# A change to a kernel

A Trainium2 kernel in raw Bass. Each change is traced through the code before it is run; then its result is given, and at the end why.

## The inputs

From the reference program:

~~~python
D_MODEL = 1024
BATCH = 1
SEQ = 512
DEPTH = 1
DEC_BATCH = 8
DEC_SEQ = 16
PAST_LEN = 256
CHUNK = 64
D_A = 512
A_GROUPS = 4
A_GROUP_DIM = D_A // A_GROUPS
GMLP_CHUNK = 128
D_B = 512
B_HEADS = 8
B_HEAD_DIM = D_B // B_HEADS
CONV_WIDTH = 4
LRU_C = 8.0
D_IN = 2 * D_A + 2 * D_B
D_MIX = D_A + D_B
PEER_HEADS = 8
N_KEYS = 128
N_EXPERTS = N_KEYS * N_KEYS
D_KEY = 256
D_HALF = D_KEY // 2
PEER_TOPK = 16
PEER_BLOCK = 128
EPS = 1e-6
kernel_name = "hybrid_gmlp_rglru_peer_stream_step"
_drawn_inputs = setup_inputs
def setup_inputs(seed: int = 0) -> dict:
    key = jax.random.key(seed)
    ks = jax.random.split(key, 32)
    f32 = jnp.float32
    nrm = lambda k, shape, s: jax.random.normal(k, shape, f32) * s
    gain = lambda k, shape: 1.0 + 0.01 * jax.random.normal(k, shape, f32)
    a0 = jax.random.uniform(ks[13], (DEPTH, D_B), f32, 0.9, 0.999) ** (1.0 / LRU_C)
    lam = jnp.log(a0) - jnp.log1p(-a0)
    return {
        "x_prompt": jax.random.normal(ks[0], (BATCH, SEQ, D_MODEL), f32),
        "x_sample": jax.random.normal(ks[1], (DEC_BATCH, DEC_SEQ, D_MODEL), f32),
        "state_conv": jax.random.normal(ks[2], (DEPTH, DEC_BATCH, CONV_WIDTH - 1, D_B), f32),
        "state_lru": 0.5 * jax.random.normal(ks[3], (DEPTH, DEC_BATCH, D_B), f32),
        "g_mix": gain(ks[4], (DEPTH, D_MODEL)),
        "w_in": nrm(ks[5], (DEPTH, D_MODEL, D_IN), D_MODEL ** -0.5),
        "g_v": gain(ks[6], (DEPTH, D_A)),
        "w_s": nrm(ks[7], (DEPTH, A_GROUPS, GMLP_CHUNK, GMLP_CHUNK), GMLP_CHUNK ** -0.5),
        "b_s": 1.0 + 0.1 * jax.random.normal(ks[8], (DEPTH, A_GROUPS, GMLP_CHUNK), f32),
        "conv_w": nrm(ks[9], (DEPTH, CONV_WIDTH, D_B), CONV_WIDTH ** -0.5),
        "conv_b": nrm(ks[10], (DEPTH, D_B), 0.02),
        "w_a": nrm(ks[11], (DEPTH, B_HEADS, B_HEAD_DIM, B_HEAD_DIM), B_HEAD_DIM ** -0.5),
        "b_a": nrm(ks[12], (DEPTH, D_B), 0.02),
        "w_i": nrm(ks[14], (DEPTH, B_HEADS, B_HEAD_DIM, B_HEAD_DIM), B_HEAD_DIM ** -0.5),
        "b_i": nrm(ks[15], (DEPTH, D_B), 0.02),
        "lam": lam,
        "g_out_a": gain(ks[16], (DEPTH, D_A)),
        "g_out_b": gain(ks[17], (DEPTH, D_B)),
        "w_out": nrm(ks[18], (DEPTH, D_MIX, D_MODEL), D_MIX ** -0.5),
        "g_ffn": gain(ks[19], (DEPTH, D_MODEL)),
        "w_q": nrm(ks[20], (DEPTH, D_MODEL, PEER_HEADS * D_KEY), D_MODEL ** -0.5),
        "k_sub1": nrm(ks[21], (DEPTH, N_KEYS, D_HALF), D_HALF ** -0.5),
        "k_sub2": nrm(ks[22], (DEPTH, N_KEYS, D_HALF), D_HALF ** -0.5),
        "u_tab": nrm(ks[23], (DEPTH, N_EXPERTS, D_MODEL), D_MODEL ** -0.5),
        "v_tab": nrm(ks[24], (DEPTH, N_EXPERTS, D_MODEL), PEER_HEADS ** -0.5),
        "g_final": gain(ks[25], (D_MODEL,)),
    }
def setup_inputs(seed=0):
    import zlib
    import numpy as np
    out = dict(_drawn_inputs(seed))
    spreads = {}
    factors = {'g_mix': 10.779,
     'g_v': 30.24,
     'b_a': 7.835,
     'b_i': 6.561,
     'g_out_a': 30.649,
     'g_out_b': 31.888,
     'g_ffn': 25.224,
     'g_final': 174.883,
     'conv_b': 3.157}
    for name, (base, spread) in spreads.items():
        noise = np.random.default_rng([zlib.crc32(name.encode()), seed]).standard_normal(out[name].shape)
        drawn = base * np.exp(spread * noise) if base else spread * noise
        out[name] = __import__('jax').numpy.asarray(drawn.astype(out[name].dtype))
    for name, factor in factors.items():
        out[name] = (out[name] * factor).astype(out[name].dtype)
    return out
~~~

## The kernel

This version passes the check below. Parts that the changes do not touch are left out, as marked.

~~~python
from contextlib import ExitStack
import concourse.bass as bass
from concourse import mybir
F32 = mybir.dt.float32
I32 = mybir.dt.int32
U32 = mybir.dt.uint32
ALU = mybir.AluOpType
ACT = mybir.ActivationFunctionType
AX_X = mybir.AxisListType.X
P = 128
D = 1024
DC = D // P
# ... lines 13 to 21 left out
TOPK = 16
SLOTS = HEADS * TOPK
CANDS = TOPK + (TOPK - 1) * 8
PAIRS = SLOTS // 2
RING = 6
# ... lines 27 to 33 left out
FRONTS = [(0,), (1, 2), (3, 4)]
FRONT_OF = {t: f for f, ts in enumerate(FRONTS) for t in ts}
ROUNDS = [4, 8, 8]
ROUND_BASE = [0, 4, 12, 20]
OUT_BASE = [0, 2, 6, 10]
X_PLACE = [0, 1, 2, 3, 0]
IDX_PLACE = [0, 2, 3, 0, 1]
SPARSE = [0, 3, 4]
DENSE = (1, 2)
DTOK = len(DENSE) * P
BLOCKS = 64
VRING = 5
# ... lines 46 to 52 stand in the diff
def out_bank(f, h, j):
    return 2 * h if f == 0 else 2 * (1 - j)
STEPS = 33
XB, GATE, VV, UU, OUT0, OUT1, WQ0 = 0, 1, 2, 3, 4, 5, 6
PIECES = 10
PIECE_START = {4: XB, 6: GATE, 10: VV, 13: UU, 20: OUT0, 24: OUT1}
PIECE_END = {5: XB, 7: GATE, 11: VV, 14: UU, 23: OUT0, 25: OUT1}
def rounds_steps(f):
    return 5 * (ROUNDS[f] - 1) + 10
def weave():
# ... lines 63 to 70 stand in the diff
        put.append((1.2 * s, ("dot", s)))
        put.append((1.2 * s + 1.21, ("mix", s)))
    for x in range(10, rounds_steps(0)):
        put.append((4.05 * (x - 10), ("II", 0, x)))
    for p in range(4, STEPS):
        put.append((1.06 + 2.2 * (p - 4), ("I", 1, p)))
    for x in range(rounds_steps(1)):
        put.append((64.07 + 1.1 * x if x < 10 else 75.07 + 3.4 * (x - 10), ("II", 1, x)))
    b, u = 77.0, 0
    for i in range(SLOTS // 2):
        put.append((b, ("dot", SLOTS // 2 + i)))
        put.append((b + 1.11, ("mix", SLOTS // 2 + i)))
        b += 1.2
        for _ in range(2 if i < 48 or i % 2 else 0):
            put.append((b, ("udot", u)))
# ... lines 86 to 88 left out
    put.append((b + 2.02, ("take", 0)))
    put.append((b + 4.02, ("norm", 0)))
    while u < SLOTS:
        put.append((b, ("udot", u)))
        b += 0.6
        u += 1
    put.append((b, ("adopt", 2)))
    for p in range(STEPS):
        put.append((b + 4.03 + 1.5 * p, ("I", 2, p)))
    for r in range(HEADS):
        for part in range(3):
            put.append((b + 55.04 + 0.9 * (3 * r + part), ("Q", r, part)))
    for x in range(4, 10):
        put.append((b + 58.08 + 2.6 * (x - 4), ("II", 2, x)))
    while u < DTOK:
        b += 0.6
        put.append((b, ("udot", u)))
        u += 1
    b += 1.0
    for x in range(10, rounds_steps(2)):
        r, k = divmod(x - 10, 5)
        put.append((b - 3 + 16 * r + 2.7 * k + 0.07, ("II", 2, x)))
    put.append((b + 0.01, ("prep",)))
    put.append((b + 0.02, ("adopt", 3)))
    s = SLOTS
    for h in range(2):
        for n in range(64):
            put.append((b + 0.1 + n, ("dot", s + n)))
            put.append((b + 1.11 + n, ("mix", s + n)))
        for n in range(BATCHES):
            put.append((b + 1.5 + 1.9 * n, ("hot", h, n)))
            put.append((b + 3.55 + 1.9 * n, ("fill", h, n)))
        b += 64
        for n in range(64):
            put.append((b + 0.1 + 1.5 * n, ("dot", s + 64 + n)))
            put.append((b + 1.61 + 1.5 * n, ("mix", s + 64 + n)))
        for n in range(BLOCKS):
            put.append((b + 0.7 + 1.5 * n, ("block", h, n)))
        b += 96
        s += SLOTS
        if h == 0:
            put.append((b + 0.05, ("adopt", 4)))
# ... lines 131 to 141 stand in the diff
def by_vector(s):
    t, k = divmod(s, SLOTS)
    if t == 0:
        return k < SLOTS // 2 and k % 2 == 1
    return k >= SLOTS // 2 or (t == 2 and k % 5 in (1, 3))
WHOLE = len(SPARSE) * SLOTS
# ... lines 148 to 150 left out
def ring_places():
    place, lay, begun, at = {}, {}, {}, 0
    for g in GATHERS:
        n = 2 if g[0] == "whole" else 1
        assert at % n == 0
        begun[at] = begun.get(at, 0) + 1
        place[g] = (at, begun[at], lay.get(at + n - 1))
        for h in range(at, at + n):
            lay[h] = g
        at = (at + n) % (2 * RING)
    return place
PLACE = ring_places()
def piece_edges():
    first, done = [], {}
    for item in ORDER:
        if item[0] == "I":
            _, f, p = item
            if p in PIECE_START:
                first.append((f, PIECE_START[p]))
            if p in PIECE_END:
                done[f, PIECE_END[p]] = len(done) + 1
        if item[0] == "II" and item[1] < 2:
            _, f, x = item
            per = ROUNDS[f] // 4
            for r in range(ROUNDS[f]):
                if x == 5 * r and r % per == 0:
                    first.append((f, WQ0 + r // per))
                if x == 5 * r + 1 and r % per == per - 1:
                    done[f, WQ0 + r // per] = len(done) + 1
        if item[0] == "Q":
            _, r, part = item
            if part == 0 and r % 2 == 0:
                first.append((2, WQ0 + r // 2))
            if part == 1 and r % 2 == 1:
                done[2, WQ0 + r // 2] = len(done) + 1
    return first, done
# ... lines 187 to 204 left out
class Steps:
    def __init__(self, eng, own, held):
        self.eng, self.own, self.held = eng, own, held
        self.count, self.last = 0, None
    def after(self):
        if self.last is not None:
            self.eng.wait_ge(*self.last)
# ... lines 212 to 214 left out
    def step(self, ins):
        self.count += 1
        ins.then_inc(self.own, 1)
        self.last = (self.own, self.count)
        return self.last
    def gives(self, ins, sem, value):
        ins.then_inc(sem, 1)
        self.last = (sem, value)
        return self.last
def hybrid_layer(nc, x_all, cols, conv_state, lru_state, w_in, w_out, w_q, ws_t, w_a, w_i, keys_t, rows, experts,
                 y_all, v_rows, state_sample, state_prompt):
    with ExitStack() as ctx:
        def sb(name, shape, dt=F32):
            return ctx.enter_context(nc.sbuf_tensor(name, [P] + shape, dt))
        def sem(name):
            return ctx.enter_context(nc.semaphore(name))
# ... lines 231 to 236 left out
        h2T = part(14336, 2048).rearrange("p (c t) -> p c t", c=DC)
# ... lines 238 to 253 left out
        qT = sb("qT", [3 * DTOK])
# ... lines 255 to 261 left out
        keys = sb("keys", [2, P])
# ... lines 263 to 265 left out
        iota = sb("iota", [P])
# ... lines 267 to 279 left out
        vals = sb("vals", [2, 2, TOPK])
        idx8 = sb("idx8", [2, 2, TOPK], U32)
        best = sb("best", [2, TOPK])
        sel = sb("sel", [2, TOPK], U32)
        selu = sb("selu", [2, 2, TOPK], U32)
        row8 = sb("row8", [2, 2, TOPK], U32)
        tagged = sb("tagged", [4, TOPK])
        e12 = sb("e12", [2, 2, TOPK])
# ... lines 288 to 291 left out
        idc = sb("idc", [4, SLOTS], I32)
# ... lines 293 to 299 left out
        cand = pick[:, 0:2 * CANDS].rearrange("p (h k) -> p h k", h=2)
        left = pick[:, 512:512 + 2 * CANDS].rearrange("p (h k) -> p h k", h=2)
        eqm = pick[:].rearrange("p (k a) -> p k a", a=TOPK)
        ws_s = pick[:, 0:GROUPS * P].rearrange("p (g n) -> p g n", g=GROUPS)
        accY = ctx.enter_context(nc.psum_tensor("accY", [P, 2, 512], F32))
        pb = ctx.enter_context(nc.psum_tensor("pb", [P, 4, 512], F32))
        pq = ctx.enter_context(nc.psum_tensor("pq", [P, 512], F32))
        psc = ctx.enter_context(nc.psum_tensor("psc", [P, 512], F32))
        pflat = pb[:].rearrange("p a b -> p (a b)")
        par_in = sem("par_in")
        rows_in = sem("rows_in")
# ... lines 311 to 321 left out
        dve_step = sem("dve_step")
# ... lines 323 to 342 left out
        growth_done = sem("growth_done")
        root_done = sem("root_done")
        yb_done = sem("yb_done")
        ybsq_done = sem("ybsq_done")
        ybT_done = sem("ybT_done")
        ssqb_done = sem("ssqb_done")
# ... lines 349 to 354 stand in the diff
        best_done = sem("best_done")
        soft_done = sem("soft_done")
        idx_ready = sem("idx_ready")
        h2_ready = sem("h2_ready")
        gat = [sem(f"gathered{r}") for r in range(2 * RING)]
        udots = sem("udots")
# ... lines 361 to 407 left out
        def width(f):
            return P * len(FRONTS[f])
# ... lines 410 to 439 left out
        def half(g):
            at = PLACE[g][0]
            return ring[:, at // 2, at % 2 * D:at % 2 * D + D]
        @block.sync
        def _(sp):
# ... lines 445 to 450 left out
            for n, (f, k) in enumerate(FIRST_USE):
                b, _, free = BUFFER[f, k]
                if free:
# ... lines 454 to 458 left out
                    else:
                        sp.wait_ge(q_done, ROUND_BASE[old] + (j - WQ0 + 1) * ROUNDS[old] // 4)
# ... lines 461 to 482 left out
        def _(pool):
# ... lines 484 to 488 left out
            nc.gpsimd.iota(ids[:, 0:P], [[1, P]], 0, 0).then_inc(pool_set, 1)
# ... lines 490 to 498 left out
            pool.dma_start(g_ffn[:], rows[0:1, 0:D].to_broadcast([P, D])).then_inc(rows_in, 16)
            pool.dma_start(keys[:], keys_t).then_inc(rows_in, 16)
            pool.dma_start(g_fin[:], rows[0:1, D:2 * D].to_broadcast([P, D])).then_inc(rows_in, 16)
            pool.dma_start(ws[:], ws_t).then_inc(wsp_in, 16)
            for spatial, loaded, count in ((ws_s, ws_in, 16 * NB), (ws[:], wsp_in, 16)):
                pool.wait_ge(loaded, count)
                nc.gpsimd.affine_select(out=spatial, in_=spatial, compare_op=ALU.is_ge, fill=0.0, base=0,
                                        pattern=[[0, GROUPS], [1, P]], channel_multiplier=-1).then_inc(pool_set, 1)
            for g in GATHERS:
                kind, s = g
                at, _, lay = PLACE[g]
# ... lines 510 to 517 stand in the diff
                    pool.sem_inc(pool_held, 1)
                index = bass.IndirectOffsetOnAxis(ap=idc[:, IDX_PLACE[t], k:k + 1], axis=0)
                if kind == "whole":
                    nc.gpsimd.indirect_dma_start(ring[:, at // 2], None, experts, index).then_inc(gat[at], 16)
                else:
                    nc.gpsimd.indirect_dma_start(half(g), None, halves, index).then_inc(gat[at], 16)
        @block.vector
        def _(v):
# ... lines 526 to 528 left out
            V.tensor_scalar(lt[:, 0], col("lam", 0, HC), -1.0, None, ALU.mult).then_inc(dve_set, 1)
# ... lines 530 to 532 left out
            V.tensor_scalar(lt[:, 3], lt[:, 2], 2.0, None, ALU.add).then_inc(dve_set, 1)
# ... lines 534 to 536 left out
            V.tensor_tensor(lt[:, 5], lt[:, 4], lt[:, 2], ALU.mult).then_inc(dve_set, 1)
            v.wait_ge(dve_set, 5)
            V.tensor_tensor(lt[:, 3], lt[:, 5], lt[:, 5], ALU.mult).then_inc(dve_set, 1)
            v.wait_ge(dve_set, 6)
            V.tensor_scalar(lt[:, 4], lt[:, 3], 1.0 / 17.0, None, ALU.mult).then_inc(dve_set, 1)
            done = 7
            for k in (15, 13, 11, 9, 7, 5, 3):
                v.wait_ge(dve_set, done)
                V.scalar_tensor_tensor(out=lt[:, 4], in0=lt[:, 4], scalar=1.0 / k, in1=lt[:, 3], op0=ALU.add,
                                       op1=ALU.mult).then_inc(dve_set, 1)
                done += 1
            v.wait_ge(dve_set, done)
            V.scalar_tensor_tensor(out=lt[:, 4], in0=lt[:, 4], scalar=1.0, in1=lt[:, 5], op0=ALU.add,
                                   op1=ALU.mult).then_inc(dve_set, 1)
            V.tensor_scalar(lt[:, 0], col("lam", 0, HC), 0.0, LRU_C, ALU.min, ALU.mult).then_inc(dve_set, 1)
            done += 2
            v.wait_ge(dve_set, done)
            V.scalar_tensor_tensor(out=lamc[:], in0=lt[:, 4], scalar=-2.0 * LRU_C, in1=lt[:, 0], op0=ALU.mult,
                                   op1=ALU.add).then_inc(dve_set, 1)
            v.wait_ge(pool_set, 3)
            V.tensor_copy(iota[:], ids[:, 0:P]).then_inc(dve_set, 1)
            v.wait_ge(dve_set, done + 2)
            conv = [None] * HC
            def front(f, p):
                ts = FRONTS[f]
                nt, w = len(ts), width(f)
# ... lines 563 to 569 left out
                if p == 3:
                    v.wait_ge(turned, 3 * f + 1)
                    per = 512 // w
# ... lines 573 to 648 left out
                if p == 18:
                    st.after()
                    if f == 0:
                        st.step(V.tensor_copy(last_s[:, :, NB * HIST:], by_seg(th(f))[:, :, :, NT - 1]))
                        st.after()
                        st.gives(V.memset(carry[:, :, 0:1], 0.0), st_ready, 1)
                    else:
                        st.step(V.tensor_copy(carry[:, :, 0:1], chan(flatB, f)[:, :, w - 1:w]))
                        st.after()
                        st.gives(V.tensor_copy(last_p[:, :, HIST:HIST + 1], carry[:, :, 0:1]), st_ready, f + 1)
                    st.after()
                    st.gives(V.tensor_tensor(th(f), th(f), gate[:, 0:HC * w], ALU.mult), yb_done, f + 1)
                if p == 22:
                    v.wait_ge(squares, NORMS * f + 7)
                    st.step(V.reciprocal(rs[:, 2:4, 0:nt], rms[:, 2:4, 0:nt]))
                for n, at in enumerate((23, 24, 25, 26)):
                    h, j = divmod(n, 2)
                    if p == at and j < nt:
                        v.wait_ge(out_done, OUT_BASE[f] + h * nt + j + 1)
                        c = slice(h * 512, h * 512 + 512)
                        x = xt[:, X_PLACE[ts[j]], c]
                        st.after()
                        b = out_bank(f, h, j)
                        st.step(V.scalar_tensor_tensor(out=x, in0=pb[:, b], scalar=rs[:, 2, j:j + 1], in1=x,
                                                       op0=ALU.mult, op1=ALU.add))
                        st.after()
                        ins = V.scalar_tensor_tensor(out=x, in0=pb[:, b + 1], scalar=rs[:, 3, j:j + 1], in1=x,
                                                     op0=ALU.mult, op1=ALU.add)
                        st.gives(ins, added, OUT_BASE[f] + h * nt + j + 1)
                if p == 28:
                    if f == 0:
                        v.wait_ge(rows_in, 48)
                    v.wait_ge(squares, NORMS * f + 9)
                    st.step(V.reciprocal(rs_ffn[:, ts[0]:ts[0] + nt], rms[:, 4, 0:nt]))
                    st.after()
                    for j in js:
                        ins = V.scalar_tensor_tensor(out=tmpA[:, j], in0=xt[:, X_PLACE[ts[j]]],
                                                     scalar=rs_ffn[:, ts[j]:ts[j] + 1], in1=g_ffn[:], op0=ALU.mult,
                                                     op1=ALU.mult)
                    st.gives(ins, h2_done, f + 1)
                if p == 30:
                    v.wait_ge(turned, 3 * f + 3)
                    if f:
                        v.wait_ge(q_done, ROUND_BASE[f])
                    per = 512 // w
                    for b in range(nt, 2 * nt):
                        ins = V.tensor_copy(h2T[:, b * per:(b + 1) * per, 0:w],
                                            pb[:, b].rearrange("p (c t) -> p c t", c=per))
                    ins.then_inc(hTv_done, 1)
# ... lines 698 to 703 stand in the diff
                        best_keys(at - 5)
                    if at == 7:
                        best_sums()
                    if at == 8:
                        next_sums(f, r)
                    if at == 9:
                        pick_numbers(f, r)
                        weights(f, r)
# ... lines 712 to 725 stand in the diff
                srcs = [psc[:, (2 * h + e) * P:(2 * h + e + 1) * P] for e in range(2)]
                lefts = [srow[:, e] for e in range(2)]
# ... lines 728 to 775 stand in the diff
                if f == 1:
# ... lines 777 to 783 stand in the diff
                st.after()
                st.step(V.tensor_tensor(by_unit(gc, f, r), gexp[:], gsum[:, 1].unsqueeze(2).to_broadcast(
                    [P, 2, TOPK]), ALU.mult))
            def dot(s):
                g = "whole", s
                if s % SLOTS == 0:
                    v.wait_ge(h2_ready, H2_TILES.index(SPARSE[s // SLOTS]) + 1)
# ... lines 791 to 793 left out
                V.tensor_tensor_reduce(out=half(g), in0=half(g), in1=h2[:], scale=1.0, scalar=0.0, op0=ALU.mult,
                                       op1=ALU.add, accum_out=zt[:, s % 8:s % 8 + 1]).then_inc(dots, 1)
            def dot_u(u):
# ... lines 797 to 803 left out
                V.tensor_tensor_reduce(out=half(g), in0=half(g), in1=h, scale=1.0, scalar=0.0, op0=ALU.mult,
                                       op1=ALU.add, accum_out=zd[:, u:u + 1]).then_inc(udots, 1)
            def add_v(s):
# ... lines 807 to 811 left out
                V.scalar_tensor_tensor(out=x, in0=ring[:, PLACE["whole", s][0] // 2, D:2 * D],
                                       scalar=coef[:, s % 8:s % 8 + 1], in1=x, op0=ALU.mult, op1=ALU.add
                                       ).then_inc(vadds, 1)
            def adopt(t):
# ... lines 816 to 822 left out
                V.scalar_tensor_tensor(out=h2[:], in0=xt[:, X_PLACE[t]], scalar=rs_ffn[:, t:t + 1], in1=g_ffn[:],
                                       op0=ALU.mult, op1=ALU.mult).then_inc(h2_ready, 1)
            def prepare():
                both = idc[:, 2:4].rearrange("p j k -> p (j k)")
# ... lines 827 to 831 left out
                V.tensor_scalar(ids[:], both, 1, P - 1, ALU.logical_shift_right, ALU.bitwise_and).then_inc(prep_step, 1)
# ... lines 833 to 851 left out
            def flush(h):
# ... lines 853 to 859 left out
            def take(t):
# ... lines 861 to 864 left out
                V.tensor_tensor(x, x, accY[:].rearrange("p a b -> p (a b)"), ALU.add).then_inc(y_taken, 1)
            def norm(t):
# ... lines 867 to 871 left out
                V.scalar_tensor_tensor(out=x, in0=x, scalar=yrms[:, n, 2:3], in1=g_fin[:], op0=ALU.mult,
                                       op1=ALU.mult).then_inc(y_ready, 1)
# ... lines 874 to 898 left out
        def _(a):
            A = nc.scalar
# ... lines 901 to 907 left out
            a.dma_start(g_v[:], rows[0:1, 2 * D:2 * D + DH].to_broadcast([P, DH])).then_inc(gv_in, 16)
            a.wait_ge(eps_set, 1)
            a.wait_ge(dve_set, 2)
            A.activation(lt[:, 2], lt[:, 1], ACT.Exp).then_inc(act_set, 1)
            def mean_root(f, k, srcs, outs, j, width):
# ... lines 913 to 916 left out
                A.activation(rms[:, j, 0:len(srcs)], ssq[:, j, 0:len(srcs)], ACT.Sqrt, bias=eps[:, 0:1],
                             scale=1.0 / width).then_inc(squares, 1)
            def front(f, p):
# ... lines 920 to 983 left out
                if p == (10 if f == 0 else 13):
# ... lines 985 to 991 left out
                    A.activation(r_t(f), a_t(f), ACT.Square).then_inc(decay_done, 1)
# ... lines 993 to 997 left out
                if p == 14:
                    a.wait_ge(growth_done, f + 1)
                    A.activation(th(f), th(f), ACT.Sqrt, scale=-1.0).then_inc(root_done, 1)
# ... lines 1001 to 1003 left out
                if p == 18:
# ... lines 1005 to 1007 left out
                    for c in range(HC):
                        o = 512 * BANK[f]["ya"] + c * w
                        ins = A.activation(vflat[:, c * w:(c + 1) * w], pflat[:, o:o + w], ACT.Copy,
                                           scale=col("g_a", c))
                    ins.then_inc(yaT_done, 1)
                if p == 19:
                    a.wait_ge(yb_done, f + 1)
                    A.activation(r_t(f), th(f), ACT.Square).then_inc(ybsq_done, 1)
                    for m in range(HC):
                        c = slice(m * w, (m + 1) * w)
                        ins = A.activation(xc[:, c], th(f)[:, c], ACT.Copy, scale=col("g_b", m))
                    ins.then_inc(ybT_done, 1)
                if p == 22:
                    a.wait_ge(ssqb_done, f + 1)
                    A.activation(rms[:, 3, 0:nt], pb[:, BANK[f]["ssq"], 0:nt], ACT.Sqrt, bias=eps[:, 0:1], scale=1.0 / DH
# ... lines 1023 to 1026 left out
                if p == 30:
                    a.wait_ge(turned, 3 * f + 3)
                    if f:
                        a.wait_ge(q_done, ROUND_BASE[f])
                    per = 512 // w
                    for b in range(nt):
                        ins = A.activation(h2T[:, b * per:(b + 1) * per, 0:w],
                                           pb[:, b].rearrange("p (c t) -> p c t", c=per), ACT.Copy)
# ... lines 1035 to 1037 left out
                    a.dma_start(v_rows, vg[:, 0]).then_inc(v_out, 16)
                if p == 23 and f == 0:
                    a.wait_ge(st_ready, 1)
                    a.dma_start(state_sample, last_s[:].rearrange("p m s -> p (m s)")).then_inc(st_out, 16)
                if p == 23 and f == 2:
                    a.wait_ge(st_ready, 3)
                    a.dma_start(state_prompt, last_p[:].rearrange("p m s -> p (m s)")).then_inc(st_out, 16)
# ... lines 1045 to 1054 stand in the diff
                        for h in range(2):
                            ins = A.activation(gexp[:, h], best[:, h], ACT.Exp, bias=nmax[:, h:h + 1],
                                               accum_out=gsum[:, 0, h:h + 1])
                        ins.then_inc(soft_done, 1)
            def keep_q(r):
                n = ROUND_BASE[2] + r
                a.wait_ge(q_done, n + 1)
                A.activation(qall[:, r], pq[:], ACT.Copy).then_inc(qT_done, 1)
            def gelu(s):
                a.wait_ge(dots, s + 1)
                e, k = s % 8, s % SLOTS
                A.activation(ge[:, e:e + 1], zt[:, e:e + 1], ACT.Gelu_apprx_tanh).then_inc(egelu, 1)
# ... lines 1067 to 1069 left out
                A.activation(coef[:, e:e + 1], ge[:, e:e + 1], ACT.Copy,
                             scale=gc[:, IDX_PLACE[SPARSE[s // SLOTS]], k:k + 1]).then_inc(coefs, 1)
                if not by_vector(s):
# ... lines 1073 to 1076 left out
                    A.activation(diag[:, (n - 1) % DIAGS], ident[:], ACT.Copy, scale=coef[:, e:e + 1]
                                 ).then_inc(diags, 1)
            def prepare():
                a.wait_ge(udots, DTOK)
                A.activation(zd[:], zd[:], ACT.Gelu_apprx_tanh).then_inc(zd_done, 1)
                a.wait_ge(prep_turned, 1)
                A.activation(qT[:, 0:512], pb[:, 0], ACT.Copy)
                A.activation(qT[:, 512:768], pb[:, 1, 0:256], ACT.Copy).then_inc(idT_done, 1)
            def scale_hot(h, n):
                k = BATCHES * h + n
                a.wait_ge(hot_done, k + 1)
                for i in range(BATCH):
                    ins = A.activation(hot1[:, k % 2, i], hot1[:, k % 2, i], ACT.Copy,
                                       scale=idT[:, 2, n * BATCH + i:n * BATCH + i + 1])
                ins.then_inc(hot_scaled, 1)
            def keep(h, n):
                k = BATCHES * h + n
                a.wait_ge(filled, k + 1)
                A.activation(cm[:, :, n * BATCH:(n + 1) * BATCH], pb[:, k % 4].rearrange("p (k i) -> p i k", k=BATCH),
                             ACT.Copy).then_inc(kept, 1)
            def square_y(t):
                n = LAST.index(t)
                a.wait_ge(y_taken, n + 1)
                A.activation(junk[:], xt[:, X_PLACE[t]], ACT.Square, accum_out=yrms[:, n, 0:1]).then_inc(y_sq, 1)
# ... lines 1101 to 1103 left out
            def store_y(t):
                a.wait_ge(y_ready, LAST.index(t) + 1)
# ... lines 1106 to 1134 left out
        def _(t):
            T = nc.tensor
# ... lines 1137 to 1146 left out
            def by_channel(f, k, bank, half):
                w = width(f)
                wt = piece(f, k)
# ... lines 1150 to 1156 left out
            def by_token(f, k, j):
                wt = piece(f, k)
# ... lines 1159 to 1164 left out
            def out_a(f, h, j):
                wt = piece(f, OUT0 + h)
# ... lines 1167 to 1170 left out
            def out_b(f, h, j):
                wt = piece_place(f, OUT0 + h)
# ... lines 1173 to 1177 left out
            def front(f, p):
                ts = FRONTS[f]
                nt, w = len(ts), width(f)
                if p == 2:
# ... lines 1182 to 1184 left out
                    turn(tmpA, 0, DC, w).then_inc(turned, 1)
# ... lines 1186 to 1232 left out
                if p == 21:
                    t.wait_ge(ybsq_done, f + 1)
                    for j in range(nt):
                        for c in range(HC):
                            ins = T.matmul(pb[:, BANK[f]["ssq"], j:j + 1],
# ... lines 1238 to 1254 left out
                if p == 29:
                    t.wait_ge(h2_done, f + 1)
                    t.wait_ge(added, OUT_BASE[f] + 2 * nt)
                    turn(tmpA, 0, DC, w).then_inc(turned, 1)
            def queries(f, r, first):
                w = width(f)
                per = 4 // len(FRONTS[f])
                heads = ROUNDS[f] // 4
                n = ROUND_BASE[f] + r
                if r == 0 and first:
                    t.wait_ge(hTa_done, 2 * f + 2)
                    t.wait_ge(hTv_done, 2 * f + 2)
                wt = piece(f, WQ0 + r // heads)
                if n and first:
                    t.wait_ge(qT_done, n)
                for q in range(0, per // 2) if first else range(per // 2, per):
                    o = (r % heads * per + q) * P
                    for c in range(DC):
                        ins = T.matmul(pq[:, q * w:(q + 1) * w], wt[:, c, o:o + P], h2T[:, c, 0:w], start=c == 0,
# ... lines 1274 to 1283 stand in the diff
                        q = qall[:, r] if f == 2 else qT
# ... lines 1285 to 1297 stand in the diff
                t.wait_ge(hTa_done, 6)
                t.wait_ge(hTv_done, 6)
                for q in range(6):
                    ins = T.transpose(pflat[:, q * P:(q + 1) * P], h2[:, q * P:(q + 1) * P], ident[:])
                ins.then_inc(prep_turned, 1)
            def fill(h, n):
# ... lines 1304 to 1311 left out
                for i in range(BATCH):
                    ins = T.matmul(pb[:, k % 4, i * BLOCKS:(i + 1) * BLOCKS], hot2[:, k % 2, i], hot1[:, k % 2, i],
                                   start=True, stop=True)
                ins.then_inc(filled, 1)
            def add_block(h, i):
# ... lines 1317 to 1320 left out
                for j in range(2):
                    for k in range(2):
                        ins = T.matmul(pb[:, 2 * j + k], cm[:, i, j * P:(j + 1) * P],
                                       vring[:, n % VRING, k * 512:(k + 1) * 512], start=i == 0, stop=i == BLOCKS - 1)
                ins.then_inc(blocks, 1)
            def weigh(s):
# ... lines 1327 to 1329 left out
                first = k == 0
                final = not any(not by_vector(o) for o in range(s + 1, s - k + SLOTS))
                if first and s:
# ... lines 1333 to 1335 left out
                for j in range(2):
                    ins = T.matmul(accY[:, j], diag[:, (n - 1) % DIAGS], ring[:, place, D + j * 512:D + (j + 1) * 512],
                                   start=first, stop=final)
                ins.then_inc(vdone, 1)
            for item in ORDER:
                if item[0] == "I":
# ... lines 1342 to 1400 left out
~~~

## The check

Each version is built for the chip and then run in the instruction-level simulator with its race detector on. The run must end, and the outputs must be finite and agree with the reference within bounds. A version can fail by a data race, a semaphore race, a deadlock, NaN or inf, wrong values, a read of memory that it has not written, or a refusal by the build. The simulator fills memory that was never written with NaN and refuses most reads of bytes that still belong to an earlier tile.

## Change 1, to the kernel above

~~~diff
--- before.py
+++ after.py
@@ -46,7 +46,7 @@
 BATCH = 8
 BATCHES = DTOK // BATCH
 H2_TILES = [0, 2, 3, 4]
-LAST = [0, 3, 1, 2, 4]
+LAST = [0, 3, 4, 1, 2]
 BANK = [dict(xb=0, gate=2, r=1, i=3, v=0, u=2, spat=1, ya=3, ssq=3),
         dict(xb=0, gate=2, r=0, i=0, v=2, u=0, spat=2, ya=0, ssq=1),
         dict(xb=0, gate=2, r=0, i=0, v=2, u=0, spat=2, ya=0, ssq=1)]
@@ -63,8 +63,8 @@
     order = [("I", 0, p) for p in range(STEPS)]
     for x in range(10):
         order.append(("II", 0, x))
-        if x < 4:
-            order.append(("I", 1, x))
+        if x in (0, 1, 4, 5):
+            order.append(("I", 1, (0, 1, 4, 5).index(x)))
     order.append(("adopt", 0))
     put = []
     for s in range(SLOTS // 2):
@@ -131,11 +131,11 @@
             put.append((b + 0.4, ("take", 3)))
             put.append((b + 1.3, ("flush", 0)))
             put.append((b + 5.02, ("norm", 3)))
-    put.append((b + 2.0, ("flush", 1)))
-    put.append((b + 2.1, ("take", 4)))
-    put.append((b + 2.2, ("norm", 1)))
-    put.append((b + 2.3, ("norm", 2)))
-    put.append((b + 2.4, ("norm", 4)))
+    put.append((b + 2.0, ("take", 4)))
+    put.append((b + 2.1, ("norm", 4)))
+    put.append((b + 2.2, ("flush", 1)))
+    put.append((b + 2.3, ("norm", 1)))
+    put.append((b + 2.4, ("norm", 2)))
     put.sort(key=lambda e: e[0])
     return order + [item for _, item in put]
 ORDER = weave()
@@ -349,6 +349,9 @@
         out_done = sem("out_done")
         added = sem("added")
         h2_done = sem("h2_done")
+        q_first = sem("q_first")
+        qT_first = sem("qT_first")
+        sc_first = sem("sc_first")
         q_done = sem("q_done")
         qT_done = sem("qT_done")
         sc_done = sem("sc_done")
@@ -510,8 +513,9 @@
                 t, k = SPARSE[s // SLOTS] if kind == "whole" else DENSE[s // SLOTS], s % SLOTS
                 f = FRONT_OF[t]
                 per = SLOTS // ROUNDS[f]
-                if k % per == 0:
-                    pool.wait_ge(idx_ready, ROUND_BASE[f] + k // per + 1)
+                if k % per == 0 or (f == 0 and k == TOPK):
+                    first = f == 0 and k == 0
+                    pool.wait_ge(idx_ready, 1 if first else ROUND_BASE[f] + k // per + 2)
                     pool.sem_inc(pool_held, 1)
                 if lay:
                     freed(pool, lay)
@@ -698,6 +702,12 @@
             def retrieve(f, x):
                 for r in range(ROUNDS[f]):
                     at = x - 5 * r
+                    if f == 0 and r == 0:
+                        if at in (5, 6):
+                            one_head(at - 5)
+                        if at == 9:
+                            weights(0, 0)
+                        continue
                     if at == 5:
                         v.wait_ge(sc_done, ROUND_BASE[f] + r + 1)
                     if at in (5, 6):
@@ -712,14 +722,14 @@
             def top_eight(t, srcs, outs, idxs, lefts, after):
                 o = slice(8 * t, 8 * t + 8)
                 made = []
-                for e in range(2):
+                for e in range(len(srcs)):
                     st.need(after[e])
                     made.append(st.step(V.max(outs[e][:, o], srcs[e])))
-                for e in range(2):
+                for e in range(len(srcs)):
                     st.need(made[e])
                     made[e] = st.step(V.max_index(idxs[e][:, o], outs[e][:, o], srcs[e]))
                 if t == 0:
-                    for e in range(2):
+                    for e in range(len(srcs)):
                         made[e] = st.step(V.match_replace(lefts[e], outs[e][:, o], srcs[e], LOWEST))
                 return made
             def best_keys(h):
@@ -728,48 +738,80 @@
                 outs, idxs = [vals[:, h, e] for e in range(2)], [idx8[:, h, e] for e in range(2)]
                 made = top_eight(0, srcs, outs, idxs, lefts, [st.last, st.last])
                 top_eight(1, lefts, outs, idxs, None, made)
-            def best_sums():
+            def sums(hs):
+                n = hs.stop - hs.start
                 st.after()
-                st.step(V.tensor_tensor(cand[:, :, 0:TOPK], vals[:, :, 0, 0].unsqueeze(2).to_broadcast([P, 2, TOPK]),
-                                        vals[:, :, 1], ALU.add))
+                st.step(V.tensor_tensor(cand[:, hs, 0:TOPK], vals[:, hs, 0, 0].unsqueeze(2).to_broadcast([P, n, TOPK]),
+                                        vals[:, hs, 1], ALU.add))
                 made = st.step(V.tensor_tensor(
-                    cand[:, :, TOPK:].rearrange("p h (a b) -> p h a b", b=8),
-                    vals[:, :, 0, 1:].unsqueeze(3).to_broadcast([P, 2, TOPK - 1, 8]),
-                    vals[:, :, 1, 0:8].unsqueeze(2).to_broadcast([P, 2, TOPK - 1, 8]), ALU.add))
-                made = [made, made]
-                top_eight(0, [cand[:, 0], cand[:, 1]], [best[:, 0], best[:, 1]], [sel[:, 0], sel[:, 1]],
-                          [left[:, 0], left[:, 1]], made)
-            def next_sums(f, r):
-                top_eight(1, [left[:, 0], left[:, 1]], [best[:, 0], best[:, 1]], [sel[:, 0], sel[:, 1]], None,
-                          [st.last, st.last])
+                    cand[:, hs, TOPK:].rearrange("p h (a b) -> p h a b", b=8),
+                    vals[:, hs, 0, 1:].unsqueeze(3).to_broadcast([P, n, TOPK - 1, 8]),
+                    vals[:, hs, 1, 0:8].unsqueeze(2).to_broadcast([P, n, TOPK - 1, 8]), ALU.add))
+                us = range(hs.start, hs.stop)
+                top_eight(0, [cand[:, u] for u in us], [best[:, u] for u in us], [sel[:, u] for u in us],
+                          [left[:, u] for u in us], [made] * n)
+            def next_eight(hs):
+                us = range(hs.start, hs.stop)
+                top_eight(1, [left[:, u] for u in us], [best[:, u] for u in us], [sel[:, u] for u in us], None,
+                          [st.last] * len(us))
+            def differences(hs):
+                n = hs.stop - hs.start
+                qs = slice(2 * hs.start, 2 * hs.stop)
+                ks = slice(2 * TOPK * hs.start, 2 * TOPK * hs.stop)
+                st.step(V.tensor_scalar(row8[:, hs, 0], sel[:, hs], 0xF8, 5, ALU.bitwise_and, ALU.logical_shift_left))
+                st.step(V.tensor_scalar(row8[:, hs, 1], sel[:, hs], 7, 8, ALU.bitwise_and, ALU.logical_shift_left))
+                st.step(V.scalar_tensor_tensor(out=tagged[:, qs], in0=iota[:, 0:TOPK].unsqueeze(1).to_broadcast(
+                    [P, 2 * n, TOPK]), scalar=256.0, in1=idx8[:, hs].rearrange("p h e a -> p (h e) a"), op0=ALU.mult,
+                    op1=ALU.add))
+                st.after()
+                st.step(V.tensor_scalar(selu[:, hs, 0], row8[:, hs, 0], 256.0, 256.0, ALU.max, ALU.subtract))
+                st.step(V.tensor_scalar(selu[:, hs, 1], row8[:, hs, 0], 256.0, 2048.0, ALU.is_equal, ALU.mult))
+                st.after()
+                st.step(V.tensor_tensor(selu[:, hs, 1], selu[:, hs, 1], row8[:, hs, 1], ALU.bitwise_or))
+                st.after()
+                st.step(V.tensor_tensor(eqm[:, ks].rearrange("p (q k) a -> p q k a", q=2 * n),
+                                        tagged[:, qs].unsqueeze(2).to_broadcast([P, 2 * n, TOPK, TOPK]),
+                                        selu[:, hs].rearrange("p h e k -> p (h e) k").unsqueeze(3).to_broadcast(
+                                            [P, 2 * n, TOPK, TOPK]), ALU.subtract))
+            def numbers(hs):
+                ks = slice(2 * TOPK * hs.start, 2 * TOPK * hs.stop)
+                st.after()
+                st.step(V.tensor_reduce(e12[:, hs].rearrange("p h e k -> p (h e k)"), eqm[:, ks], AX_X, ALU.min,
+                                        apply_absolute_value=True))
+                st.after()
+            def negate_best(f, r):
                 guard = st.gives(V.tensor_scalar(nmax[:], best[:, :, 0], -1.0, None, ALU.mult), best_done,
                                  ROUND_BASE[f] + r + 1)
                 v.wait_ge(*guard)
-                st.step(V.tensor_scalar(row8[:, :, 0], sel[:], 0xF8, 5, ALU.bitwise_and, ALU.logical_shift_left))
-                st.step(V.tensor_scalar(row8[:, :, 1], sel[:], 7, 8, ALU.bitwise_and, ALU.logical_shift_left))
-                st.step(V.scalar_tensor_tensor(out=tagged[:], in0=iota[:, 0:TOPK].unsqueeze(1).to_broadcast(
-                    [P, 4, TOPK]), scalar=256.0, in1=idx8[:].rearrange("p h e a -> p (h e) a"), op0=ALU.mult,
-                    op1=ALU.add))
-                st.after()
-                st.step(V.tensor_scalar(selu[:, :, 0], row8[:, :, 0], 256.0, 256.0, ALU.max, ALU.subtract))
-                st.step(V.tensor_scalar(selu[:, :, 1], row8[:, :, 0], 256.0, 2048.0, ALU.is_equal, ALU.mult))
-                st.after()
-                st.step(V.tensor_tensor(selu[:, :, 1], selu[:, :, 1], row8[:, :, 1], ALU.bitwise_or))
-                st.after()
-                st.step(V.tensor_tensor(eqm.rearrange("p (q k) a -> p q k a", q=4),
-                                        tagged[:].unsqueeze(2).to_broadcast([P, 4, TOPK, TOPK]),
-                                        selu[:].rearrange("p h e k -> p (h e) k").unsqueeze(3).to_broadcast(
-                                            [P, 4, TOPK, TOPK]), ALU.subtract))
+            BOTH = slice(0, 2)
+            def best_sums():
+                sums(BOTH)
+            def next_sums(f, r):
+                next_eight(BOTH)
+                negate_best(f, r)
+                differences(BOTH)
+            def one_head(u):
+                hs = slice(u, u + 1)
+                v.wait_ge(sc_done if u else sc_first, 1)
+                best_keys(u)
+                sums(hs)
+                next_eight(hs)
+                if u:
+                    negate_best(0, 0)
+                else:
+                    st.after()
+                differences(hs)
+                numbers(hs)
+                st.gives(V.scalar_tensor_tensor(out=idc[:, 0, u * TOPK:(u + 1) * TOPK], in0=e12[:, u, 0],
+                                                scalar=float(P), in1=e12[:, u, 1], op0=ALU.mult, op1=ALU.add),
+                         idx_ready, u + 1)
             def by_unit(t, f, r):
                 if f == 0:
                     return t[:, 0, 2 * r * TOPK:2 * (r + 1) * TOPK].rearrange("p (h k) -> p h k", h=2)
                 a = IDX_PLACE[FRONTS[f][0]]
                 return t[:, a:a + 2, r * TOPK:(r + 1) * TOPK]
             def pick_numbers(f, r):
-                st.after()
-                st.step(V.tensor_reduce(e12[:].rearrange("p h e k -> p (h e k)"), eqm, AX_X, ALU.min,
-                                        apply_absolute_value=True))
-                st.after()
+                numbers(BOTH)
                 out = eid[:] if f == 1 else by_unit(idc, f, r)
                 ins = V.scalar_tensor_tensor(out=out, in0=e12[:, :, 0], scalar=float(P), in1=e12[:, :, 1], op0=ALU.mult,
                                              op1=ALU.add)
@@ -777,7 +819,7 @@
                     st.step(ins)
                     st.after()
                     ins = V.tensor_scalar(by_unit(idc, f, r), eid[:], 2.0, None, ALU.mult)
-                st.gives(ins, idx_ready, ROUND_BASE[f] + r + 1)
+                st.gives(ins, idx_ready, ROUND_BASE[f] + r + 2)
             def weights(f, r):
                 v.wait_ge(soft_done, ROUND_BASE[f] + r + 1)
                 st.step(V.reciprocal(gsum[:, 1], gsum[:, 0]))
@@ -1045,10 +1087,15 @@
             def retrieve(f, x):
                 for r in range(ROUNDS[f]):
                     n = ROUND_BASE[f] + r
-                    if x == 5 * r + 2 and f < 2:
+                    if n == 0 and x == 0:
+                        a.wait_ge(q_first, 1)
+                        A.activation(qT[:, 0:256], pq[:, 0:256], ACT.Copy).then_inc(qT_first, 1)
+                    if n == 0 and x == 2:
+                        a.wait_ge(q_done, 1)
+                        A.activation(qT[:, 256:512], pq[:, 256:512], ACT.Copy).then_inc(qT_done, 1)
+                    if x == 5 * r + 2 and n and f < 2:
                         a.wait_ge(q_done, n + 1)
-                        if n:
-                            a.wait_ge(sc_done, n)
+                        a.wait_ge(sc_done, n)
                         A.activation(qT[:, 0:512], pq[:], ACT.Copy).then_inc(qT_done, 1)
                     if x == 5 * r + 8:
                         a.wait_ge(best_done, n + 1)
@@ -1274,10 +1321,22 @@
                                        stop=c == DC - 1)
                 if not first:
                     ins.then_inc(q_done, 1)
+                elif n == 0:
+                    ins.then_inc(q_first, 1)
+            def score(f, q, u):
+                w = width(f)
+                for e in range(2):
+                    o = (2 * u + e) * P if f == 0 else e * w + u * P
+                    ins = T.matmul(psc[:, (2 * u + e) * P:(2 * u + e + 1) * P], q[:, o:o + P], keys[:, e], start=True,
+                                   stop=True)
+                return ins
             def retrieve(f, x):
-                w = width(f)
                 for r in range(ROUNDS[f]):
                     n = ROUND_BASE[f] + r
+                    if n == 0 and x == 1:
+                        t.wait_ge(qT_first, 1)
+                        t.wait_ge(rows_in, 48)
+                        score(f, qT, 0).then_inc(sc_first, 1)
                     if f < 2 and x in (5 * r, 5 * r + 1):
                         queries(f, r, x == 5 * r)
                     if x == 5 * r + 4:
@@ -1285,13 +1344,8 @@
                         t.wait_ge(qT_done, n + 1)
                         if n:
                             t.wait_ge(best_done, n)
-                        if n == 0:
-                            t.wait_ge(rows_in, 48)
-                        for u in range(2):
-                            for e in range(2):
-                                o = (2 * u + e) * P if f == 0 else e * w + u * P
-                                ins = T.matmul(psc[:, (2 * u + e) * P:(2 * u + e + 1) * P], q[:, o:o + P],
-                                               keys[:, e], start=True, stop=True)
+                        for u in range(2) if n else (1,):
+                            ins = score(f, q, u)
                         ins.then_inc(sc_done, 1)
             def turn_prepared():
                 t.wait_ge(prepared, 1)
~~~

### Trace

1. The diff in order.
 - `LAST` becomes `[0, 3, 4, 1, 2]`: it renumbers the `yrms` column, `y_taken` and `y_ready` counts.
 - `weave`: `("I", 1, 0..3)` now follow `("II", 0, x)` at x = 0, 1, 4, 5.
 - End of `weave`: `take 4`, `norm 4` move ahead of `flush 1`, `norm 1`, `norm 2`.
 - Three new semaphores: `q_first`, `qT_first`, `sc_first`.
 - Pool: the `idx_ready` wait values shift by one, with an extra wait at k = 16 of front 0.
 - Vector: round 0 of front 0 is done head by head in `one_head`, over slices of `vals`, `pick`, `selu`, `e12`, `idc`.
 - Scalar: round 0 evacuates `pq` to `qT` in two halves.
 - Tensor: the first half of round 0 gives `q_first`; head 0 is scored at x = 1 with `sc_first`, head 1 at x = 4 with `sc_done`.

2. `LAST`. `square_y` and `store_y` wait on `LAST.index(t) + 1`. Issue order is now take 0, take 3, take 4, then flush 1. `take(4)` gives the third `y_taken`, and `LAST.index(4) + 1 = 3`. Tiles 1 and 2 take places 4 and 5, which matches `flush(1)` coming after. The bodies of `flush` are left out, so its two increments cannot be read; the order printed is consistent.

3. Indices for Pool. Front 0 has `per = 128 // 4 = 32`. k = 0 waits for 1, k = 16 waits for 0 + 0 + 2 = 2, k = 32 waits for 3, k = 96 waits for 5. On Vector, `one_head(0)` gives 1, `one_head(1)` gives 2, round 1 gives 0 + 1 + 2 = 3, round 3 gives 5. Front 1 starts at 4 + 0 + 2 = 6 on both sides, and the last round of front 2 gives 12 + 7 + 2 = 21, waited at k = 112 as 12 + 7 + 2. Head 0 writes `idc[:, 0, 0:16]` and head 1 writes 16:32, so the slots read after each wait are written. `pool_held` gains one increment; no printed line waits on it.

4. `pq` halves. With w = 128 and per = 4, the first call of `queries` writes `pq[:, 0:256]` and signals `q_first`; the second writes 256:512 of the same bank. Does Scalar's copy of 0:256 run beside the second half? Tensor at x = 1 first does `t.wait_ge(qT_first, 1)`, and `qT_first` is incremented by that very copy. Only then does `queries(f, 0, False)` issue. Scalar's second copy waits for `q_done` 1, and round 1 waits for `qT_done` 1. Closed, including the bank.

5. `qT` for head 0. `score(f, qT, 0)` reads columns 0:256, written by the first copy; `keys` is covered by `rows_in` 48. Head 1 reads 256:512 after `qT_done` 1. Each read has its writer.

6. `pick` in slices. For u = 0, `cand` is 0:136, `left` is 512:648, `eqm[:, 0:32]` is columns 0:512. For u = 1, `cand` is 136:272, `left` is 648:784, `eqm` is 512:1024. The writing of `eqm` for head 0 covers `cand` of head 1, which is made later, after `numbers(0)` has ended with `st.after()`. The writing of `eqm` for head 1 covers `left[:, 1]`, already consumed by `next_eight`, and chained `st.after()` calls stand between. Shapes: `eqm[:, ks]` has 32 rows of 16, viewed as q = 2, k = 16, which fits `[P, 2, 16, 16]`.

7. `best_done` for round 0 is given once, from `negate_best(0, 0)` in head 1, where `best` of both heads is full. Scalar at x = 8 waits for 1 and `weights(0, 0)` at x = 9 waits for `soft_done` 1. No cycle there.

8. `psc`. It is `[P, 512]` fp32, 2048 bytes per partition, one bank. Head 0 scores go to 0:256 and head 1 scores to 256:512. Does Tensor write the second half while Vector reads the first? Vector at x = 5 enters `one_head(0)`, whose only printed wait on Tensor is `sc_first` ≥ 1. It then runs `V.max`, `V.max_index` and `V.match_replace` directly on `psc[:, 0:128]` and `psc[:, 128:256]`. Tensor, after giving `sc_first` at x = 1, runs the second half of the queries, then at x = 4 waits only for `qT_done` 1 before writing `psc[:, 256:512]`. `if n: t.wait_ge(best_done, n)` does not apply at n = 0.

9. Can something else order that pair? Forward: Tensor's write would have to follow Vector's reads. The waits before it are `qT_done`, given by Scalar after `q_done` 1; that chain contains no increment from `one_head(0)`. Backward: Vector's reads would have to follow Tensor's write. Tensor's signals after the write are `sc_done` and, from `("I", 1, 2)`, `turned` 4. Vector waits for `sc_done` only in `one_head(1)`, and for `turned` 4 at p = 3, which comes after `("II", 0, 5)` in the new order. The early Vector lines of `front` are partly left out, but at p = 0..2 a wait on a signal from Scalar's p = 0..2 carries at most `qT_done`, which precedes the write rather than follows it. So the pair is unordered.

10. Weight of step 8. The columns are disjoint, so no bytes are shared. The Trainium skill's page "PSUM — Partial Sum Buffer" states that a TensorE write and a VectorE read of one bank and quadrant at once raise `PSUM_COLLISION`, with disjoint columns included, and asks for semaphores by bank. Both accesses cover all 128 partitions of the same bank. In the old code `sc_done` 1 came after both heads, and `best_done` held the next round, so the bank was never shared.

11. The reorder of front 1. Tensor's p = 2 turn now sits after x = 4, Vector's p = 3 after x = 5; every engine follows the same `ORDER`, and `one_head(0)` needs only Tensor's x = 1 item. No wait loops back in the printed lines. The edges in `piece_edges` are recomputed from `ORDER`, and the piece starts of front 1 begin at p = 4, which did not move across round 0.

12. Weighing. Counts, slices and halves of `pq` close. The unordered pair on the `psc` bank is the one open fault: Vector's top-eight on head 0 beside Tensor's score of head 1. Whether the detector goes by ordering or by actual overlap is the remaining doubt; the early score exists so that Vector may begin before head 1 is scored. The forecast is a PSUM bank conflict on `psc`, met in round 0 of front 0.

Verdict before the run: it fails with a data race (chance of passing: 32 in 100).

### Result

The version failed with a data race.

~~~text
PsumBankConflict: PSUM bank conflict (core 0): PE WRITE(psc) and the earlier DVE READ(psc) both use PSUM bank 7, partitions 0-31, and nothing orders them: the earlier instruction is DVE instruction #68 and engine PE is only synchronized with DVE instructions through #62.
Prior Instruction I-3820 : DVE MatchReplace out=[dt.float32@pick_set+128:[[1024, 128], [1, 128]]] in=[dt.float32@vals_set+16:[[64, 128], [1, 8]], dt.float32@psc_set+128:[[512, 128], [1, 128]]] imm_value=-3e+38  update:S[dve_step]++1
Current Instruction I-12180 :  PE Matmult wait:S[qT_done]>=1 out=[dt.float32@psc_set+256:[[512, 128], [1, 128]]] in=[dt.float32@keys_set:[[256, 128], [1, 128]], dt.float32@qT_set+256:[[768, 128], [1, 128]]] start_tensor_calc=True stop_tensor_calc=True tile_size=(128, 128) tile_position=(0, 0) 
~~~

## Trying a fix

Steps 8 and 9 found this. DVE #68, the MatchReplace reading `psc` from column 128, is in `one_head(0)`; the Matmult writing from column 256 waits only for `qT_done` 1, with PE synchronized through #62. Tensor needs a later Vector signal: `idx_ready` 1 already exists.

~~~diff
--- before.py
+++ after.py
@@ -1345,4 +1345,6 @@
                         if n:
                             t.wait_ge(best_done, n)
+                        else:
+                            t.wait_ge(idx_ready, 1)
                         for u in range(2) if n else (1,):
                             ins = score(f, q, u)
~~~

`idx_ready` 1 comes from the last instruction of `one_head(0)`, after every read of head 0's scores. `one_head(0)` needs `sc_first`, given before the new wait, so no printed cycle arises. The second increment follows `sc_done` 1 and hence the wait, so the count is safe. Head 0 keeps its early indices. The left-out lines around `flush`, `pool_held` and front 1 could still hide a second fault; the balance favours a pass. Chance of passing: 82 in 100.

The patched version passed the check.

The run shows that nothing else fails the check with this wait in place; the patched version was not run on a chip. The patch cures the fault with more order than needed: Tensor waits for the end of `one_head(0)`, though the last read of `psc` there is in the first `top_eight`. It gives up scoring head 1 beside the rest of head 0. A signal right after those reads would do.

## Why change 1 failed

The rule that any two engines on one bank and quadrant must be ordered, disjoint columns included, comes from the Trainium skill's PSUM page. It also says colliding reads mostly return wrong data, so on a chip head 0's scores may be read wrong when the two overlap (not run). Before the change, `sc_done` followed both heads' scores, and `best_done` held later rounds back.

The trace in hindsight. The forecast was right. Step 8 decided it, naming `V.match_replace` on `psc[:, 128:256]` against the write of `psc[:, 256:512]`, which includes the printed pair; step 9 showed that nothing orders it.

Two slips, neither of which touches the cause. Step 1 says "the `idx_ready` wait values shift by one", but at k = 0 of front 0 the wait stays 1, as step 3 states. Step 9 says that Vector waits for `sc_done` only in `one_head(1)`; that holds for round 0 alone, since `retrieve` also waits for it in the later rounds, after the reads in question.

Step 9 rested partly on left-out Vector lines of `front`, and the bodies of `flush` in step 2 and any left-out waits on `pool_held` in step 3 stayed unread. The failing run settles the first: the message calls the read the earlier access, so no Vector wait held it behind the write. It also settles step 12's doubt, since the checker reports that "nothing orders them". The pass of the patched version shows no fault in the other two.

To carry over. When a change signals part of a PSUM bank's results early, so that another engine may start reading, check that every access by a different engine to the same bank and quadrants is ordered before or after those reads, even at disjoint columns.
